# A change to a kernel

A Trainium2 kernel in raw Bass. Each change is traced through the code before it is run; then its result is given, and at the end why.

## The inputs

From the reference program:

~~~python
D_MODEL = 1024
BATCH = 1
SEQ = 1024
DEPTH = 1
DEC_BATCH = 8
DEC_SEQ = 1
PAST_LEN = 1024
PAGE_SIZE = 128
N_HEADS = 8
HEAD_DIM = 64
D_ATTN = N_HEADS * HEAD_DIM
IDX_HEADS = 4
IDX_DIM = 64
TOPK_MAX = 256
Q_BLOCK = 128
SSM_WIDTH = 512
GROUP_CH = 16
N_GROUPS = SSM_WIDTH // GROUP_CH
STATE_DIM = 64
D_FF = 2816
NORM_EPS = 1e-6
NEG_BIG = -1e30
PROJ_SIZES = (D_ATTN, D_ATTN, D_ATTN, IDX_HEADS * IDX_DIM, IDX_DIM, IDX_HEADS, SSM_WIDTH, 2 * D_MODEL)
PROJ_DIM = sum(PROJ_SIZES)
PROJ_SPLITS = [int(s) for s in np.cumsum(PROJ_SIZES)[:-1]]
kernel_name = "dsa_s5_gated_macaron_step"
~~~

The reference program's inputs, by name, type and shape:

~~~text
x_prompt: float32 [1, 1024, 1024]
x_sample: float32 [8, 1, 1024]
cache_k: float32 [1, 80, 128, 8, 64]
cache_v: float32 [1, 80, 128, 8, 64]
cache_kidx: float32 [1, 80, 128, 64]
state_ssm_re: float32 [1, 8, 32, 64]
state_ssm_im: float32 [1, 8, 32, 64]
page_table: int32 [8, 8]
g_ffn1: float32 [1, 1024]
w1_gate: float32 [1, 1024, 2816]
w1_up: float32 [1, 1024, 2816]
w1_down: float32 [1, 2816, 1024]
g_mix: float32 [1, 1024]
w_in: float32 [1, 1024, 4420]
a_re: float32 [1, 32, 64]
a_im: float32 [1, 32, 64]
log_dt: float32 [1, 32]
b_re: float32 [1, 32, 64, 16]
b_im: float32 [1, 32, 64, 16]
c_re: float32 [1, 32, 16, 64]
c_im: float32 [1, 32, 16, 64]
d_skip: float32 [1, 512]
w_glu: float32 [1, 512, 512]
b_glu: float32 [1, 512]
w_pa: float32 [1, 512, 1024]
w_pb: float32 [1, 512, 1024]
w_out: float32 [1, 1024, 1024]
g_ffn2: float32 [1, 1024]
w2_gate: float32 [1, 1024, 2816]
w2_up: float32 [1, 1024, 2816]
w2_down: float32 [1, 2816, 1024]
g_final: float32 [1024]
~~~

## The kernel

This version passes the check below. Parts that the changes do not touch are left out, as marked.

~~~python
from collections import namedtuple
from contextlib import ExitStack
import numpy as np
import concourse.bass as bass
from concourse import mybir
F32 = mybir.dt.float32
F32R = mybir.dt.float32r
I32 = mybir.dt.int32
U32 = mybir.dt.uint32
ALU = mybir.AluOpType
ACT = mybir.ActivationFunctionType
AX = mybir.AxisListType
P = 128
D = 1024
KD = D // P
TP, TS = 1024, 8
T = TP + TS
NCH = 3
CH = T // NCH
# ... lines 20 to 24 left out
class Space:
    pass
def record(name, fields):
# ... lines 28 to 34 stand in the diff
            if n >= 3:
                act.wait_ge(s.sum, s.was.sum + n - 2)
            nc.scalar.activation(m.sg[:, n % 3, :], m.x[:, k, cols(c)], ACT.Square).then_inc(s.sq, 1)
    squares(0)
# ... lines 39 to 44 stand in the diff
            n = c * KD + k
            act.wait_ge(s.xn, s.was.xn + n + 1)
            nc.scalar.activation(m.xn[:, k, 0, cols(c)], m.hf[:, n % 3, :], ACT.Copy).then_inc(s.hi, 1)
def norm_pe(nc, pe, m, s):
    for n in range(NCH * KD):
        c, k = divmod(n, KD)
        if c == 2 and k == 0:
            pe.wait_ge(s.var, s.was.var + 1)
# ... lines 53 to 55 left out
def norm_dve(nc, dve, m, s, gain):
    for c in range(NCH):
        dve.wait_ge(s.sum, s.was.sum + KD * (c + 1))
        nc.vector.tensor_scalar(m.rstd[:, 0, :], m.ps[:, 6 + c % 2, :CH], 1.0 / D, EPS, ALU.mult,
                                ALU.add).then_inc(s.var, 1)
        dve.wait_ge(s.std, s.was.std + c + 1)
        nc.vector.reciprocal(m.rstd[:, 2, :], m.rstd[:, 1, :]).then_inc(s.rs, 1)
        dve.wait_ge(s.rs, s.was.rs + c + 1)
        for k in range(KD):
            n = c * KD + k
            if n >= 3:
                dve.wait_ge(s.lo, s.was.lo + n - 2)
# ... lines 68 to 84 stand in the diff
                sp.wait_ge(s.wlo, s.was.wlo + 2 * f + half - 1)
            w = (w_gate, w_up)[half].rearrange("(k p) n -> p k n", p=P)
            sp.dma_start(m.wr[:, half, :].rearrange("p (k n) -> p k n", k=KD),
                         w[:, :, bass.ds(f * P, P)]).then_inc(s.wraw[half], 16)
    def down(p, skip_wait=False):
        for e in range(2):
# ... lines 91 to 97 stand in the diff
    with sp.Fori(0, (NPAIR - 1) // 2) as i:
        for q in range(2):
            p = 2 * i + 1 + q
# ... lines 101 to 112 stand in the diff
            if used:
                act.wait_ge(s.mul, s.was.mul + NCH * (f - 1) + c + 1)
            nc.scalar.activation(m.sg[:, c, :], m.ps[:, c, :CH], ACT.Silu).then_inc(s.silu, 1)
    def split_down(p, used=True):
        for e in range(2):
            act.wait_ge(s.draw[e], s.was.draw + 16 * (p + 1))
            if used:
                act.wait_ge(s.down, s.was.down + NCH * KD * p)
            nc.scalar.activation(m.dh[:, e, 0, :], m.dr[:, e, :], ACT.Copy).then_inc(s.dhi, 1)
    def pair(p, e0_used=True, last=False):
        f = 2 * p
# ... lines 124 to 145 stand in the diff
            nc.gpsimd.tensor_tensor(m.hh[:, slot, 1, cols(c)], m.hf[:, c, :],
                                    m.hh[:, slot, 0, cols(c)].bitcast(F32), ALU.subtract).then_inc(s.hlo, 1)
    def split_down(p):
        for e in range(2):
            pool.wait_ge(s.dhi, s.was.dhi + 2 * p + e + 1)
            nc.gpsimd.tensor_tensor(m.dh[:, e, 1, :], m.dr[:, e, :],
                                    m.dh[:, e, 0, :].bitcast(F32), ALU.subtract).then_inc(s.dlo, 1)
    def pair(p, par, last=False):
# ... lines 154 to 164 stand in the diff
        pair(2 * i + 2, 0)
    pair(NPAIR - 2, 1)
    pair(NPAIR - 1, 0, last=True)
def ffn_pe(nc, pe, m, s):
    def gate_up(f, e, used=True):
        pe.wait_ge(s.wlo, s.was.wlo + 2 * f + 2)
# ... lines 171 to 183 left out
    def down(p, par, used=True):
# ... lines 185 to 211 left out
    down(NPAIR - 1, 0)
def ffn_dve(nc, dve, m, s):
    def hidden(f, slot, used=True, reuse=True):
# ... lines 215 to 220 stand in the diff
                                    ALU.mult).then_inc(s.mul, 1)
            dve.wait_ge(s.mul, s.was.mul + NCH * f + c + 1)
            nc.vector.tensor_copy(m.hh[:, slot, 0, cols(c)], m.hf[:, c, :]).then_inc(s.hhi, 1)
    def accumulate(p):
        for n in range(NCH * KD):
            o, c = divmod(n, NCH)
            dve.wait_ge(s.down, s.was.down + NCH * KD * p + n + 1)
# ... lines 228 to 247 left out
NORM_ADDS = dict(sq=NCH * KD, sum=NCH * KD, var=NCH, std=NCH, rs=NCH, xn=NCH * KD, hi=NCH * KD, lo=NCH * KD)
FFN_ADDS = dict(whi=2 * NF, wlo=2 * NF, gate=NCH * NF, up=NCH * NF, silu=NCH * NF, mul=NCH * NF, hhi=NCH * NF,
# ... lines 250 to 253 left out
    s["wraw"] = [sem(f"{name}_gate_landed"), sem(f"{name}_up_landed")]
    s["draw"] = [sem(f"{name}_down_even_landed"), sem(f"{name}_down_odd_landed")]
    return s
def after_uses(s, norms, ffns):
    was = {n: norms * c for n, c in NORM_ADDS.items()} | {n: ffns * c for n, c in FFN_ADDS.items()}
    return record("FfnSems", s | {"was": record("Counts", was)})
def ffn_memory(sb, m, name):
    m.wh = sb(f"{name}_weights_split", [P, 4, 2, KD * P], F32R)
    m.wr = sb(f"{name}_weights_raw", [P, 2, KD * P])
# ... lines 263 to 268 left out
N_HEADS, HD = 8, 64
D_ATTN = N_HEADS * HD
IDX_HEADS, IDX = 4, 64
TOPK = 256
SSM_W = 512
C_Q, C_K, C_V = 0, D_ATTN, 2 * D_ATTN
C_QI = 3 * D_ATTN
C_KI = C_QI + IDX_HEADS * IDX
C_U = C_KI + IDX + IDX_HEADS
C_G = C_U + SSM_W
NB = TP // P
NEG = -1e30
TAKEN = -3e38
GROUPS = (("ki", C_KI, IDX + IDX_HEADS, 1), ("qi", C_QI, P, 2), ("q", C_Q, P, 4), ("k", C_K, P, 4),
# ... lines 283 to 292 left out
def mix_memory(sb, m):
    m.qT = sb("q_T", [P, 4, T])
    m.kT = sb("k_T", [P, 4, T])
    m.qiT = sb("q_index_T", [P, 2, T])
    m.kiw = sb("k_index_and_weights_T", [P, T])
    m.ki2 = sb("k_index_T_high", [P, T])
    m.score = sb("scores", [P, SCORE_COLS])
    m.wi = sb("index_weights", [P, NB, IDX_HEADS])
    m.top8 = sb("top8", [P, 8])
    m.smp_i = sb("sample_index_rows", [TS, IDX_HEADS * IDX + IDX_HEADS])
    m.bias01 = sb("bias_of_first_blocks", [P, 2 * P])
def proj_memory(sb, m):
    m.ph = sb("in_weights_split", [P, 2, 2, KD * P], F32R)
    m.pr = sb("in_weights_raw", [P, 2, KD * P])
    m.tmp = sb("projected", [P, 2, T])
# ... lines 308 to 314 stand in the diff
        if units <= 2:
            for j in range(units):
                body(name, j, (f + j) % 2, f + j)
# ... lines 318 to 322 left out
def run_units(engine, body, after=lambda name: None):
    for name in each_unit(engine, body):
        after(name)
TOKEN_MAJOR = ("ki", "q", "k", "v", "u")
TMAJ_BEFORE = {}
_n = 0
for _name, _, _, _units in GROUPS:
    TMAJ_BEFORE[_name] = _n
# ... lines 331 to 360 stand in the diff
            act.wait_ge(s.score, IDX_HEADS * (NB - 2))
        for c in range(NCH):
            act.wait_ge(s.mm, NCH * u + c + 1)
            src = m.ps[:width, 3 * par + c, :CH]
            if name in ("q", "k"):
                to = m.qT if name == "q" else m.kT
                nc.scalar.activation(to[:, bass.ds(j, 1), cols(c)].rearrange("p a t -> p (a t)"), src, ACT.Copy)
# ... lines 368 to 376 left out
    def turn_out(name, j, par, u):
        width = IDX if name == "ki" else P
# ... lines 379 to 381 left out
        for half in range(2):
            act.wait_ge(s.tr, 3 * n + half + 1)
            if name == "u":
                dst = m.stage[:].rearrange("p b n -> p (b n)").rearrange("p (g r c) -> p g r c", g=8, r=8)
                dst = dst[:, :, 4 * half:4 * half + 4, :]
                src = m.ps[:, 6 + half, :].rearrange("p (r g c) -> p g r c", r=4, g=8)
            else:
                dst = m.stage[:, 4 * half:4 * half + 4, :width]
                src = m.ps[:, 6 + half, :].rearrange("p (b n) -> p b n", b=4)[:, :, :width]
# ... lines 391 to 401 left out
        act.dma_start(smp[:, c0], m.stage_s[:, :width]).then_inc(s.dram, 16)
    def after(name):
        if name == "ki":
            act.wait_ge(s.ev, NCH)
            act.dma_start(m.ki2[IDX:2 * IDX, :], m.kiw[0:IDX, :]).then_inc(s.ki_copied, 16)
            act.wait_ge(s.wi_T, 1)
            nc.scalar.activation(m.wi[:].rearrange("p b h -> p (b h)"), m.ps[:, 6, :NB * IDX_HEADS],
# ... lines 409 to 414 stand in the diff
            act.wait_ge(s.wi, 3)
            act.dma_start(o.qi_s, m.smp_i[:, :2 * P]).then_inc(s.smp_out, 16)
            act.dma_start(o.wi_s, m.smp_i[:, 2 * P:]).then_inc(s.smp_out, 16)
            for n, (b, h) in enumerate((b, h) for b in range(2, NB) for h in range(IDX_HEADS)):
                w = (b + 1) * P
                act.wait_ge(s.dots, n + 1)
                if n >= 2:
                    act.wait_ge(s.score, n - 1)
# ... lines 423 to 440 stand in the diff
        width = dict((g[0], g[2]) for g in GROUPS)[name]
        static = isinstance(u, int)
        pe.wait_ge(s.lo, u + 1)
        if not (static and u < 2):
            pe.wait_ge(s.ev, NCH * (u - 1))
        if name == "q":
            pe.wait_ge(s.relu, IDX_HEADS * (NB - 2))
# ... lines 448 to 458 left out
    def turn(name, j, par, u):
        width = IDX if name == "ki" else P
        n = u - FIRST[name] + TMAJ_BEFORE[name]
        src = m.kiw[:, :] if name == "ki" else m.tmp[:, par, :]
# ... lines 463 to 483 left out
    def after(name):
# ... lines 485 to 492 left out
        for n, (b, h) in enumerate((b, h) for b in range(2, NB) for h in range(IDX_HEADS)):
            lo = (h % 2) * IDX
# ... lines 495 to 497 left out
            for k0 in range(0, (b + 1) * P, 512):
                k1 = min(k0 + 512, (b + 1) * P)
                mm = nc.tensor.matmul(m.ps[:, 4 + 2 * (n % 2) + k0 // 512, :k1 - k0],
                                      m.qiT[lo:lo + IDX, h // 2, b * P:(b + 1) * P],
# ... lines 502 to 507 stand in the diff
        w = (b + 1) * P
        sc = m.score[:, SCORE_AT[b]:SCORE_AT[b] + w]
        dve.wait_ge(s.relu, n + 1)
        if h == 0:
            nc.vector.tensor_scalar(sc, m.tmp[:, n % 2, :w], m.wi[:, b, 0:1], None,
                                    ALU.mult).then_inc(s.score, 1)
        else:
            dve.wait_ge(s.score, n)
            nc.vector.scalar_tensor_tensor(out=sc, in0=m.tmp[:, n % 2, :w], scalar=m.wi[:, b, h:h + 1],
                                           in1=sc, op0=ALU.mult, op1=ALU.add).then_inc(s.score, 1)
    dve.wait_ge(s.score, IDX_HEADS * (NB - 2))
    for b in range(2, NB):
        diag = m.score[:, SCORE_AT[b] + b * P:SCORE_AT[b] + (b + 1) * P]
        nc.vector.tensor_tensor(diag, diag, m.bias01[:, P:], ALU.add).then_inc(s.chain, 1)
    dve.wait_ge(s.chain, NB - 2)
# ... lines 523 to 529 stand in the diff
    def issued(self, instruction):
        instruction.then_inc(self.sem, 1)
        self.n += 1
        return self.n
    def done(self, *instructions):
        for x in instructions:
            self.issued(x)
        self.engine.wait_ge(self.sem, self.n)
# ... lines 538 to 540 left out
def best_keys(nc, dve, steps, m, groups, k, work):
    V = nc.vector
# ... lines 543 to 546 left out
    found, cand, flip, bit, top, reach = (m.sel_i[:, q, :] for q in range(6))
# ... lines 548 to 616 left out
        steps.done(V.tensor_tensor_scan(out=place, data0=equal, data1=equal, initial=0.0, op0=ALU.add,
                                        op1=ALU.bypass))
        steps.done(V.scalar_tensor_tensor(out=equal, in0=place, scalar=need[:, q:q + 1], in1=equal,
                                          op0=ALU.is_le, op1=ALU.mult))
        steps.done(V.scalar_tensor_tensor(out=t, in0=t, scalar=lim, in1=equal, op0=ALU.is_gt, op1=ALU.add))
# ... lines 622 to 629 left out
def att_pe(nc, pe, m, s, samples):
    def qk(n):
        b, h = STEPS[n]
        lo = (h % 2) * HD
        if n >= 2:
            pe.wait_ge(s.biased, n - 1)
        for k0 in range(0, (b + 1) * P, 512):
            k1 = min(k0 + 512, (b + 1) * P)
# ... lines 638 to 650 left out
    def pv(n):
        b, h = STEPS[n]
        lo = (h % 2) * HD
# ... lines 654 to 670 left out
def att_dve(nc, dve, m, s, samples):
# ... lines 672 to 693 left out
    def low(n):
        b, h = STEPS[n]
        lo = (h % 2) * HD
# ... lines 697 to 709 left out
def att_act(nc, act, m, s, samples):
# ... lines 711 to 724 left out
    def high(n):
        b, h = STEPS[n]
        lo = (h % 2) * HD
# ... lines 728 to 739 left out
PAGE = 128
PAST = TP
# ... lines 742 to 756 stand in the diff
AT_OUT = AT_PV + PV_EVERY * TS
def smp_memory(sb, m):
    m.kidx = sb("past_k_index", [P, TS, PER_ROW, IDX])
    m.newi = sb("new_index_rows", [TS, IDX_HEADS + 1, IDX])
    m.sm8 = sb("new_small", [TS, 32 + IDX_HEADS * IDX])
def smp_views(m):
# ... lines 763 to 777 stand in the diff
    m.of = take(4 * TS).rearrange("p (j b) -> p j b", j=4)
# ... lines 779 to 785 stand in the diff
    rows = cache.rearrange("n (r q) c -> (n r) (q c)", q=PER_ROW)
# ... lines 787 to 794 stand in the diff
    sp.dma_start(m.newi[:, IDX_HEADS, :], o.ki_s).then_inc(s.small_out, 16)
    sp.dma_start(m.newi[:, :IDX_HEADS, :].rearrange("p h d -> p (h d)"), o.qi_s).then_inc(s.small_out, 16)
    sp.dma_start(m.sm8[:, 0:IDX_HEADS], o.wi_s).then_inc(s.small_out, 16)
    sp.wait_ge(s.ln_out, 1)
    sp.dma_start(o.ln_s, m.sm8[:, 16:24]).then_inc(s.small, 16)
    sp.wait_ge(s.small, 16)
    sp.dma_start(m.s64[:, 4, :], o.ln_s.rearrange("(a b) c -> a (b c)", a=1)
                 .to_broadcast([P, TS * N_HEADS])).then_inc(s.ln_in, 16)
def smp_pool(nc, pool, m, s, i):
    G = nc.gpsimd
    steps = Steps(pool, s.tree)
# ... lines 806 to 814 stand in the diff
        while n > 1:
# ... lines 816 to 823 stand in the diff
    pool.wait_ge(s.total, 1)
    G.partition_all_reduce(m.s64[:, 3, :], m.s64[:, 2, :], P, bass.bass_isa.ReduceOp.add).then_inc(s.pc, 1)
# ... lines 826 to 831 stand in the diff
        c[0] += 1
        ins.then_inc(s.c, 1)
        dve.wait_ge(s.c, c[0])
    V = nc.vector
    S = lambda n: m.s64[:, n, :]
    S2 = lambda n: m.s64[:, n, :].rearrange("p (b h) -> p b h", b=TS)
    by_page = [P, TS, PER_ROW, N_HEADS]
    per_head = lambda n: m.s64[:, n, :].rearrange("p (b a h) -> p b a h", b=TS, a=1).to_broadcast(by_page)
    def new_keys():
        dve.wait_ge(s.small_out, 96)
        ip = m.sm8[:, 32:].rearrange("p (h d) -> p h d", h=IDX_HEADS)
        link(V.tensor_tensor(ip, m.newi[:, :IDX_HEADS, :],
                             m.newi[:, IDX_HEADS:, :].to_broadcast([TS, IDX_HEADS, IDX]), ALU.mult))
        link(V.tensor_reduce(m.sm8[:, 4:8], ip, AX.X, ALU.add))
        link(V.tensor_scalar(m.sm8[:, 4:8], m.sm8[:, 4:8], 0.0, None, ALU.max))
        link(V.tensor_tensor(m.sm8[:, 4:8], m.sm8[:, 4:8], m.sm8[:, 0:4], ALU.mult))
# ... lines 848 to 872 stand in the diff
            dve.wait_ge(s.top, 2 * r + 1)
            V.match_replace(out=m.row, in_to_replace=m.sm8[:, 24:32], in_values=m.row,
                            imm_value=TAKEN).then_inc(s.top, 1)
            dve.wait_ge(s.top, 2 * r + 2)
    def mask():
        link(V.tensor_scalar(m.row, m.row, TAKEN / 2, NEG, ALU.is_gt, ALU.mult))
        dve.sem_inc(s.rows, 1)
        V.tensor_scalar(m.sm8[:, 16:24], m.sm8[:, 8:16], HD ** -0.5, m.row[:, NK - 1:NK], ALU.mult,
                        ALU.add).then_inc(s.ln_out, 1)
    def maxima():
# ... lines 883 to 890 left out
    def subtract():
# ... lines 892 to 897 left out
    def probabilities():
# ... lines 899 to 903 left out
        V.tensor_tensor(m.pn, m.s64[:TS, 5, :].rearrange("p (b h) -> p b h", b=TS),
                        m.ident[:TS, :TS, None].to_broadcast([TS, TS, N_HEADS]), ALU.mult).then_inc(s.ready, 1)
    def outputs():
        dve.wait_ge(s.vmm, TS)
        pv = m.ps[:, 7, P:P + 4 * TS * 2].rearrange("p (b j e) -> p j b e", j=4, e=2)
        for e in range(2):
            r = slice(64 * e, 64 * e + 64)
# ... lines 911 to 944 stand in the diff
            out = m.ps[:, 7, P + 8 * b + 2 * j:P + 8 * b + 2 * j + 2]
            for g in range(PER_ROW):
                nc.tensor.matmul(out, m.page[:, b % 2, g, j * P:(j + 1) * P], m.lg[:, b, g, 2 * j:2 * j + 2],
                                 start=(g == 0), stop=False)
            mm = nc.tensor.matmul(out, m.vnew[:, j * P:(j + 1) * P], m.pn[:, b, 2 * j:2 * j + 2],
# ... lines 950 to 958 stand in the diff
    return before
def smp_act(nc, act, m, s):
    def before(n):
        if n == AT_SOFT + 1:
            act.wait_ge(s.ready, 1)
            lg = m.lg.rearrange("p b j h -> p (b j h)")
            nc.scalar.activation(lg, lg, ACT.Exp).then_inc(s.exp, 1)
            nc.scalar.activation(m.s64[:, 5, :], m.s64[:, 5, :], ACT.Exp).then_inc(s.exp, 1)
    return before
NG, GC, NS = 32, 16, 64
L = 8
NCK = TP // L
NI = NG // 2
HI = NI // 2
# ... lines 973 to 1001 left out
    m.rows = sb("parameter_rows", [NI, 3, P])
# ... lines 1003 to 1056 left out
def ssm_act(nc, act, m, s):
# ... lines 1058 to 1095 left out
    for h in range(8):
        j, half = h // 2, h % 2
# ... lines 1098 to 1119 left out
    mm = nc.tensor.matmul
# ... lines 1121 to 1196 left out
        j, half = h // 2, h % 2
# ... lines 1198 to 1226 left out
def ssm_dve(nc, dve, m, s):
    V = nc.vector
    cnt = [0]
    def done(*ins):
        for x in ins:
            x.then_inc(s.c, 1)
        cnt[0] += len(ins)
        dve.wait_ge(s.c, cnt[0])
# ... lines 1235 to 1252 left out
    pr = lambda n: m.ps[:, 0, n * NI:(n + 1) * NI]
# ... lines 1254 to 1264 left out
    src = k("dti")
    for part in TWO_PI:
        done(V.scalar_tensor_tensor(out=k("r"), in0=k("n"), scalar=-part, in1=src, op0=ALU.mult, op1=ALU.add))
        src = k("r")
# ... lines 1269 to 1282 left out
        top = [x.to_broadcast([P, NI, n]) for x in pw(n, n + 1)]
# ... lines 1284 to 1295 left out
    sh = [P, NI, L, GC]
# ... lines 1297 to 1300 left out
    sh = [P, NI, L + 1, GC]
# ... lines 1302 to 1311 left out
    for h in range(2):
        il = slice(h * HI, (h + 1) * HI)
        E = lambda a, b: [m.E[:, q, :, a:b] for q in range(2)]
# ... lines 1315 to 1323 left out
        S = [m.ps[:, 4 * h + 2 * q:4 * h + 2 * q + 2, :].rearrange("p a (i n) -> p (a i) n", n=NCK) for q in range(2)]
# ... lines 1325 to 1362 left out
    m.wh = sb("branch_weights_split", [P, 2, 2, KD * P], F32R)
    m.wr = sb("branch_weights_raw", [P, 2, KD * P])
# ... lines 1365 to 1391 left out
    def split(t):
        e = t % 2
        act.wait_ge((s.raw0, s.raw1)[e], 32 * (t // 2 + 1))
        if t >= 2:
            act.wait_ge(s.b, NCH * (t - 1))
        nc.scalar.activation(m.wh[:, e, 0, :], m.wr[:, e, :], ACT.Copy).then_inc(s.hi, 1)
# ... lines 1398 to 1414 left out
    def split(t):
        pool.wait_ge(s.hi, t + 1)
        nc.gpsimd.tensor_tensor(m.wh[:, t % 2, 1, :], m.wr[:, t % 2, :], m.wh[:, t % 2, 0, :].bitcast(F32),
                                ALU.subtract).then_inc(s.lo, 1)
# ... lines 1419 to 1484 left out
IO_SEMS = ("x_in0", "x_in1", "turned", "kept", "gain_in", "gain_T", "gains", "const", "sq", "sum", "var", "std",
# ... lines 1486 to 1491 left out
        rows = P if b < NB else TS
        if b >= 2:
            sp.wait_ge(s.turned, 2 * (b - 1))
        src = i.x_prompt[b * P:(b + 1) * P, :] if b < NB else i.x_sample
        sp.dma_start(m.xin[:rows, b % 2, :], src).then_inc((s.x_in0, s.x_in1)[b % 2], 16)
def in_pe(nc, pe, m, s):
# ... lines 1498 to 1500 left out
    for b in range(NB + 1):
        rows = P if b < NB else TS
# ... lines 1503 to 1512 left out
def in_act(nc, act, m, s):
    act.wait_ge(s.gain_T, 1)
    nc.scalar.activation(m.gains[:], m.ps[:, 7, :4 * KD], ACT.Copy).then_inc(s.gains, 1)
    for b in range(NB + 1):
        rows = P if b < NB else TS
# ... lines 1518 to 1529 left out
def fin_act(nc, act, m, s, o):
# ... lines 1531 to 1538 left out
    for b in range(NB + 1):
        rows = P if b < NB else TS
# ... lines 1541 to 1546 left out
def fin_pe(nc, pe, m, s):
# ... lines 1548 to 1556 left out
    for b in range(NB + 1):
        rows = P if b < NB else TS
# ... lines 1559 to 1577 left out
def fin_sp(nc, sp, m, s, i, o):
    for b in range(NB + 1):
        rows = P if b < NB else TS
        sp.wait_ge(s.staged, 2 * b + 2)
        dst = o.y_prompt[b * P:(b + 1) * P, :] if b < NB else o.y_sample
# ... lines 1583 to 1594 left out
def build_layer(nc, i, o):
    with ExitStack() as stack:
        def sem(name):
            return stack.enter_context(nc.semaphore(name))
# ... lines 1599 to 1610 left out
        base = Space()
# ... lines 1612 to 1623 left out
        base.ps = stack.enter_context(nc.psum_tensor("ps", [P, 8, 512], F32))
# ... lines 1625 to 1630 left out
        m_f1, m_f2, m_mix, m_out, m_fin = (space() for _ in range(5))
# ... lines 1632 to 1648 left out
        s_io = sems("io", IO_SEMS)
        s_ffn = ffn_sems(sem, "ffn")
        s_mix = sems("mix", MIX_SEMS)
# ... lines 1652 to 1655 left out
        s_f1, s_nm, s_f2 = after_uses(s_ffn, 0, 0), after_uses(s_ffn, 1, 1), after_uses(s_ffn, 2, 1)
# ... lines 1657 to 1662 left out
        def _(sp):
            in_sp(nc, sp, m_in, s_io, i)
            rows = PAGE // PER_ROW
            for j in range(N_PAGES):
                sp.dma_start(base.pages[rows * j:rows * (j + 1), :],
# ... lines 1668 to 1678 stand in the diff
            barrier(sp, 5)
            ssm_sp(nc, sp, m_ssm, s_ssm, i, o)
            barrier(sp, 6)
# ... lines 1682 to 1700 stand in the diff
            ssm_act(nc, act, m_ssm, s_ssm)
# ... lines 1702 to 1708 stand in the diff
        @block.vector
        def _(dve):
            nc.vector.memset(base.ones[:], 1.0).then_inc(s_io.const, 1)
            rows = PAGE // PER_ROW
            dve.wait_ge(s_io.table, 16 * N_PAGES)
            dve.wait_ge(s_io.iota, 1)
            steps = Steps(dve, s_io.steps)
# ... lines 1716 to 1738 left out
            fin_dve(nc, dve, m_fin, s_io)
        @block.gpsimd
        def _(pool):
            nc.gpsimd.memset(base.ident[:], 0.0).then_inc(s_io.const, 1)
            pool.wait_ge(s_io.const, 2)
            nc.gpsimd.affine_select(out=base.ident[:], in_=base.ident[:], compare_op=ALU.not_equal, fill=1.0,
# ... lines 1745 to 1751 stand in the diff
            pool.wait_ge(s_io.leave, 1)
            nc.gpsimd.affine_select(out=m_mix.bias01[:, P:], in_=m_mix.bias01[:, P:], compare_op=ALU.is_ge, fill=NEG,
                                    base=0, pattern=[[-1, P]], channel_multiplier=1)
# ... lines 1755 to 1761 stand in the diff
            smp_pool(nc, pool, m_mix, s_smp, i)
            barrier(pool, 5)
            ssm_pool(nc, pool, m_ssm, s_ssm)
# ... lines 1765 to 1771 stand in the diff
        def _(pe):
            in_pe(nc, pe, m_in, s_io)
            barrier(pe, 1)
            norm_pe(nc, pe, m_f1, s_f1)
            ffn_pe(nc, pe, m_f1, s_f1)
# ... lines 1777 to 1843 left out
    for name, shape in OUTS:
# ... lines 1845 to 1848 left out
~~~

## The check

Each version is built for the chip and then run in the instruction-level simulator with its race detector on. The run must end, and the outputs must be finite and agree with the reference within bounds. A version can fail by a data race, a semaphore race, a deadlock, NaN or inf, wrong values, a read of memory that it has not written, or a refusal by the build. The simulator fills memory that was never written with NaN and refuses most reads of bytes that still belong to an earlier tile.

## Change 1, to the kernel above

~~~diff
--- before.py
+++ after.py
@@ -28,7 +28,7 @@
     return namedtuple(name, list(fields))(**fields)
 def cols(c):
     return slice(c * CH, (c + 1) * CH)
-def norm_act(nc, act, m, s):
+def norm_act(nc, act, m, s, first_weights):
     def squares(c):
         for k in range(KD):
             n = c * KD + k
@@ -39,6 +39,8 @@
     for c in range(NCH):
         if c + 1 < NCH:
             squares(c + 1)
+        if c == 0:
+            first_weights()
         act.wait_ge(s.var, s.was.var + c + 1)
         nc.scalar.activation(m.rstd[:, 1, :], m.rstd[:, 0, :], ACT.Sqrt).then_inc(s.std, 1)
         for k in range(KD):
@@ -68,17 +70,14 @@
             nc.vector.scalar_tensor_tensor(out=m.hf[:, n % 3, :], in0=m.x[:, k, cols(c)],
                                            scalar=gain[:, k:k + 1], in1=m.rstd[:, 2, :],
                                            op0=ALU.mult, op1=ALU.mult).then_inc(s.xn, 1)
-def norm_pool(nc, pool, m, s):
+def norm_pool(nc, pool, m, s, first_weights):
+    first_weights()
     for n in range(NCH * KD):
         c, k = divmod(n, KD)
         pool.wait_ge(s.hi, s.was.hi + n + 1)
         nc.gpsimd.tensor_tensor(m.xn[:, k, 1, cols(c)], m.hf[:, n % 3, :],
                                 m.xn[:, k, 0, cols(c)].bitcast(F32), ALU.subtract).then_inc(s.lo, 1)
-def ffn_sp(nc, sp, m, s, w_gate, w_up, w_down, first_wait):
-    def load_unit(f, half, static):
-        u = 2 * f + half if static is None else static
-        w = (w_gate, w_up)[half]
-        return u, w
+def ffn_sp(nc, sp, m, s, w_gate, w_up, w_down):
     def gate_up(f, skip_wait=False):
         for half in range(2):
             if not skip_wait:
@@ -91,7 +90,6 @@
             if not skip_wait:
                 sp.wait_ge(s.dlo, s.was.dlo + 2 * p + e - 1)
             sp.dma_start(m.dr[:, e, :], w_down[bass.ds((2 * p + e) * P, P), :]).then_inc(s.draw[e], 16)
-    first_wait(sp)
     gate_up(0, True)
     gate_up(1)
     down(0, True)
@@ -101,12 +99,12 @@
             gate_up(2 * p)
             gate_up(2 * p + 1)
             down(p)
+def ffn_act_split(nc, act, m, s, f, e, half, used=True):
+    act.wait_ge(s.wraw[half], s.was.wraw + 16 * (f + 1))
+    if used:
+        act.wait_ge(s.up, s.was.up + NCH * (f - 1))
+    nc.scalar.activation(m.wh[:, 2 * e + half, 0, :], m.wr[:, half, :], ACT.Copy).then_inc(s.whi, 1)
 def ffn_act(nc, act, m, s):
-    def split_unit(f, e, half, used=True):
-        act.wait_ge(s.wraw[half], s.was.wraw + 16 * (f + 1))
-        if used:
-            act.wait_ge(s.up, s.was.up + NCH * (f - 1))
-        nc.scalar.activation(m.wh[:, 2 * e + half, 0, :], m.wr[:, half, :], ACT.Copy).then_inc(s.whi, 1)
     def silu(f, used=True):
         for c in range(NCH):
             act.wait_ge(s.gate, s.was.gate + NCH * f + c + 1)
@@ -124,22 +122,20 @@
         for e in range(2):
             if not (last and e):
                 for half in range(2):
-                    split_unit(f + e + 1, (e + 1) % 2, half, e0_used or e)
+                    ffn_act_split(nc, act, m, s, f + e + 1, (e + 1) % 2, half, e0_used or e)
             silu(f + e, e0_used or e)
         split_down(p, e0_used)
-    for half in range(2):
-        split_unit(0, 0, half, False)
     pair(0, False)
     with act.Fori(0, (NPAIR - 1) // 2 - 1) as i:
         pair(2 * i + 1)
         pair(2 * i + 2)
     pair(NPAIR - 2)
     pair(NPAIR - 1, last=True)
+def ffn_pool_split(nc, pool, m, s, f, e, half):
+    pool.wait_ge(s.whi, s.was.whi + 2 * f + half + 1)
+    nc.gpsimd.tensor_tensor(m.wh[:, 2 * e + half, 1, :], m.wr[:, half, :],
+                            m.wh[:, 2 * e + half, 0, :].bitcast(F32), ALU.subtract).then_inc(s.wlo, 1)
 def ffn_pool(nc, pool, m, s):
-    def split_unit(f, e, half):
-        pool.wait_ge(s.whi, s.was.whi + 2 * f + half + 1)
-        nc.gpsimd.tensor_tensor(m.wh[:, 2 * e + half, 1, :], m.wr[:, half, :],
-                                m.wh[:, 2 * e + half, 0, :].bitcast(F32), ALU.subtract).then_inc(s.wlo, 1)
     def hidden(f, slot):
         for c in range(NCH):
             pool.wait_ge(s.hhi, s.was.hhi + NCH * f + c + 1)
@@ -154,11 +150,9 @@
         for e in range(2):
             if not (last and e):
                 for half in range(2):
-                    split_unit(2 * p + e + 1, (e + 1) % 2, half)
+                    ffn_pool_split(nc, pool, m, s, 2 * p + e + 1, (e + 1) % 2, half)
             hidden(2 * p + e, 2 * par + e)
         split_down(p)
-    for half in range(2):
-        split_unit(0, 0, half)
     pair(0, 0)
     with pool.Fori(0, (NPAIR - 1) // 2 - 1) as i:
         pair(2 * i + 1, 1)
@@ -215,6 +209,8 @@
         for c in range(NCH):
             dve.wait_ge(s.silu, s.was.silu + NCH * f + c + 1)
             dve.wait_ge(s.up, s.was.up + NCH * f + c + 1)
+            if not used:
+                dve.wait_ge(s.lo, s.was.lo + NCH * KD)
             if used:
                 dve.wait_ge(s.hlo, s.was.hlo + NCH * (f - 1) + c + 1)
             nc.vector.tensor_tensor(m.hf[:, c, :], m.sg[:, c, :], m.ps[:, NCH + c, :CH],
@@ -308,7 +304,7 @@
     m.stage = sb("token_major", [P, 8, P])
     m.stage_s = sb("token_major_samples", [TS, P])
 MIX_SEMS = ("hi", "lo", "mm", "ev", "tr", "tev", "staged", "ki_copied", "wi_T", "wi", "smp_T", "smp_out", "dots", "relu",
-            "score", "chain", "steps", "gate_out", "dram", "raw0", "raw1")
+            "score", "chain", "steps", "gate_out", "dram", "bcast", "rows", "turned", "taken", "link", "raw0", "raw1")
 def each_unit(engine, body):
     for name, _, _, units in GROUPS:
         f = FIRST[name]
@@ -331,30 +327,31 @@
     if _name in TOKEN_MAJOR:
         _n += _units
 N_TMAJ = _n
-def proj_sp(nc, sp, m, s, w_in, o):
+def proj_sp(nc, sp, m, s, w_in, o, x_away):
     w = w_in.rearrange("(k p) n -> p k n", p=P)
     col = {g[0]: g[1] for g in GROUPS}
     raw = (s.raw0, s.raw1)
     def load(name, j, par, u):
+        if name == "qi" and j == 1:
+            x_away()
         width = dict((g[0], g[2]) for g in GROUPS)[name]
         if not (isinstance(u, int) and u < 2):
             sp.wait_ge(s.lo, u - 1)
         sp.dma_start(m.pr[:, par, :].rearrange("p (k n) -> p k n", k=KD)[:, :, :width],
                      w[:, :, bass.ds(j * P + col[name], width)]).then_inc(raw[par], 16)
     run_units(sp, load)
-def proj_act(nc, act, m, s, o):
-    raw = (s.raw0, s.raw1)
-    def split(u, par, width=P):
-        act.wait_ge(raw[par], 8 * (u - par) + 16)
-        if not (isinstance(u, int) and u < 2):
-            act.wait_ge(s.mm, NCH * (u - 1))
-        src = m.pr[:, par, :].rearrange("p (k n) -> p k n", k=KD)[:, :, :width]
-        dst = m.ph[:, par, 0, :].rearrange("p (k n) -> p k n", k=KD)[:, :, :width]
-        nc.scalar.activation(dst, src, ACT.Copy).then_inc(s.hi, 1)
+def proj_act_split(nc, act, m, s, u, par, width=P):
+    act.wait_ge((s.raw0, s.raw1)[par], 8 * (u - par) + 16)
+    if not (isinstance(u, int) and u < 2):
+        act.wait_ge(s.mm, NCH * (u - 1))
+    src = m.pr[:, par, :].rearrange("p (k n) -> p k n", k=KD)[:, :, :width]
+    dst = m.ph[:, par, 0, :].rearrange("p (k n) -> p k n", k=KD)[:, :, :width]
+    nc.scalar.activation(dst, src, ACT.Copy).then_inc(s.hi, 1)
+def proj_act(nc, act, m, s, s_io, o):
     def unit(name, j, par, u):
         width = dict((g[0], g[2]) for g in GROUPS)[name]
         if not (isinstance(u, int) and u == N_UNITS - 1):
-            split(u + 1, 1 - par)
+            proj_act_split(nc, act, m, s, u + 1, 1 - par)
         out = {"ki": lambda c: m.kiw[:width, cols(c)],
                "qi": lambda c: m.qiT[:, j, cols(c)]}.get(name, lambda c: m.tmp[:, par, cols(c)])
         if name == "q":
@@ -409,6 +406,12 @@
                                  ACT.Copy, scale=(IDX_HEADS * IDX) ** -0.5).then_inc(s.wi, 1)
             nc.scalar.activation(m.smp_i[:, 2 * P:], m.ps[:TS, 6, 2 * P:2 * P + IDX_HEADS],
                                  ACT.Copy, scale=(IDX_HEADS * IDX) ** -0.5).then_inc(s.wi, 1)
+        if name == "k":
+            act.wait_ge(s.smp_out, 32)
+            act.wait_ge(s_io.x_away, 16)
+            for dst, src in ((m.wib, o.wi_s), (m.qib, o.qi_s)):
+                act.dma_start(dst, src.rearrange("(a b) c -> a (b c)", a=1)
+                              .to_broadcast([P, dst.shape[1]])).then_inc(s.bcast, 16)
         if name == "qi":
             act.wait_ge(s.smp_T, 1)
             nc.scalar.activation(m.smp_i[:, :2 * P], m.ps[:TS, 7, :2 * P], ACT.Copy).then_inc(s.wi, 1)
@@ -423,18 +426,20 @@
                 nc.scalar.activation(m.tmp[:, n % 2, :w],
                                      m.ps[:, 4 + 2 * (n % 2):6 + 2 * (n % 2), :]
                                      .rearrange("p a n -> p (a n)")[:, :w], ACT.Relu).then_inc(s.relu, 1)
-    split(0, 0, IDX + IDX_HEADS)
     run_units(act, unit, after)
     act.wait_ge(s.dram, 32 * N_TMAJ)
     act.wait_ge(s.smp_out, 32)
     act.wait_ge(s.gate_out, 16 * 2 * KD)
+def proj_pool_split(nc, pool, m, s, name, par, u):
+    width = dict((g[0], g[2]) for g in GROUPS)[name]
+    pool.wait_ge(s.hi, u + 1)
+    v = [x.rearrange("p (k n) -> p k n", k=KD)[:, :, :width]
+         for x in (m.ph[:, par, 1, :], m.pr[:, par, :], m.ph[:, par, 0, :])]
+    nc.gpsimd.tensor_tensor(v[0], v[1], v[2].bitcast(F32), ALU.subtract).then_inc(s.lo, 1)
 def proj_pool(nc, pool, m, s):
     def unit(name, j, par, u):
-        width = dict((g[0], g[2]) for g in GROUPS)[name]
-        pool.wait_ge(s.hi, u + 1)
-        v = [x.rearrange("p (k n) -> p k n", k=KD)[:, :, :width]
-             for x in (m.ph[:, par, 1, :], m.pr[:, par, :], m.ph[:, par, 0, :])]
-        nc.gpsimd.tensor_tensor(v[0], v[1], v[2].bitcast(F32), ALU.subtract).then_inc(s.lo, 1)
+        if name != "ki":
+            proj_pool_split(nc, pool, m, s, name, par, u)
     run_units(pool, unit)
 def proj_pe(nc, pe, m, s, s_norm):
     def unit(name, j, par, u):
@@ -502,6 +507,7 @@
                                       keys[lo:lo + IDX, k0:k1], start=True, stop=True)
             mm.then_inc(s.dots, 1)
     run_units(pe, unit, after)
+    smp_pe_rows(nc, pe, m, s)
 def select_dve(nc, dve, m, s, s_io):
     dve.wait_ge(s.wi, 1)
     for n, (b, h) in enumerate((b, h) for b in range(2, NB) for h in range(IDX_HEADS)):
@@ -523,7 +529,8 @@
     dve.wait_ge(s_io.x_away, 16)
     tile = lambda b: m.score[:, SCORE_AT[b]:SCORE_AT[b] + (b + 1) * P]
     best_keys(nc, dve, Steps(dve, s.steps), m, ([tile(b) for b in (7, 4, 3)], [tile(b) for b in (6, 5, 2)]), TOPK,
-              m.x[:].rearrange("p k t -> p (k t)")[:, :2 * TP].rearrange("p (n w) -> p n w", n=2))
+              m.work)
+    smp_dve_scores(nc, dve, m, s, s_io)
 class Steps:
     def __init__(self, engine, sem):
         self.engine, self.sem, self.n = engine, sem, 0
@@ -742,15 +749,14 @@
 N_PAGES = PAST // PAGE
 PER_ROW = PAST // P
 NK = PAST + 1
-SMP_SEMS = ("small", "small_out", "bcast", "c", "pc", "tree",
-            "rows", "turned", "taken", "top", "found", "mask_T", "k0", "k1", "v0", "v1", "kdone", "ln_out", "ln_in",
+SMP_SEMS = ("small", "small_out", "qb_in", "ddots", "c", "pc", "tree",
+            "rows", "top", "found", "mask_T", "k0", "k1", "v0", "v1", "kdone", "ln_out", "ln_in",
             "peak", "exp", "total", "ready", "olo", "vmm")
 AT_NEW = 2
-AT_DOTS = AT_NEW + TS + 1
-AT_ROWS = AT_DOTS + 1
-AT_TOP = AT_ROWS + 1
+AT_TOP = AT_NEW + 1
 ROUNDS = 2
 AT_MASK = AT_TOP + TOPK // 8 // ROUNDS
+AT_KEYS = {6: 1, 11: 3, 15: 5, 19: 7}
 AT_SOFT = AT_MASK + 3
 AT_PV = AT_SOFT + 3
 PV_EVERY = 3
@@ -763,15 +769,17 @@
     x = m.x[:].rearrange("p k t -> p (k t)")
     m.page = x[:, :2 * PER_ROW * D_ATTN].rearrange("p (b j c) -> p b j c", b=2, j=PER_ROW)
     h = m.spare
+    ends = np.cumsum([2 * TP, TS * IDX_HEADS * IDX, PER_ROW * IDX_HEADS * IDX, TS * PER_ROW * IDX_HEADS,
+                      TS * PER_ROW, TS * IDX_HEADS]).tolist()
+    work, m.qib, m.iprod, dot, sk, m.wib = (x[:, a:b] for a, b in zip([0] + ends, ends))
+    m.work = work.rearrange("p (n w) -> p n w", n=2)
+    m.dot = dot.rearrange("p (b j h) -> p b j h", b=TS, j=PER_ROW)
+    m.sk = sk.rearrange("p (b j) -> p b j", b=TS)
     at = [0]
     def take(n, rows=P):
         at[0] += n
         return h[:rows, at[0] - n:at[0]]
     m.qb = take(TS * D_ATTN).rearrange("p (b c) -> p b c", b=TS)
-    m.iprod = take(PER_ROW * IDX_HEADS * IDX)
-    m.dot = take(TS * PER_ROW * IDX_HEADS).rearrange("p (b j h) -> p b j h", b=TS, j=PER_ROW)
-    m.sk = take(TS * PER_ROW).rearrange("p (b j) -> p b j", b=TS)
-    m.wib = take(TS * IDX_HEADS)
     m.kb = take(PER_ROW * TS).rearrange("p (j b) -> p j b", j=PER_ROW)
     m.lg = take(TS * PER_ROW * N_HEADS).rearrange("p (b j h) -> p b j h", b=TS, j=PER_ROW)
     m.s64 = take(8 * TS * N_HEADS).rearrange("p (n c) -> p n c", n=8)
@@ -779,7 +787,7 @@
     m.pn = take(TS * N_HEADS, TS).rearrange("p (b h) -> p b h", b=TS)
     m.vnew = take(D_ATTN, TS)
     assert at[0] <= KD * T
-    m.qib = m.qiT[:].rearrange("p j t -> p (j t)")[:, :TS * IDX_HEADS * IDX]
+    m.kprod = m.kidx[:].rearrange("p b j d -> p (b j d)")
     m.qkn = m.kiw[:TS, :2 * D_ATTN].rearrange("p (n c) -> p n c", n=2)
     m.row = m.ki2[:TS, :NK]
 def smp_load(pool, m, b, dst, cache, land):
@@ -787,8 +795,8 @@
     pool.indirect_dma_start(dst.rearrange("p q c -> p (q c)"), None, rows,
                             bass.IndirectOffsetOnAxis(ap=m.pages[:, b:b + 1].bitcast(U32), axis=0)).then_inc(land, 16)
 def smp_sp(nc, sp, m, s, i, o):
-    for dst, src in ((m.wib, o.wi_s), (m.qib, o.qi_s), (m.qb.rearrange("p b c -> p (b c)"), o.q_s)):
-        sp.dma_start(dst, src.rearrange("(a b) c -> a (b c)", a=1).to_broadcast([P, dst.shape[1]])).then_inc(s.bcast, 16)
+    sp.dma_start(m.qb.rearrange("p b c -> p (b c)"), o.q_s.rearrange("(a b) c -> a (b c)", a=1)
+                 .to_broadcast([P, TS * D_ATTN])).then_inc(s.qb_in, 16)
     sp.dma_start(m.qkn[:, 0, :], o.q_s).then_inc(s.small_out, 16)
     sp.dma_start(m.qkn[:, 1, :], o.k_s).then_inc(s.small_out, 16)
     sp.dma_start(m.vnew, o.v_s).then_inc(s.small_out, 16)
@@ -806,9 +814,9 @@
     page = lambda b: m.page[:, b % 2]
     for b in range(2):
         smp_load(pool, m, b, page(b), i.cache_k, (s.k0, s.k1)[b])
-    pool.wait_ge(s.bcast, 48)
-    for b in range(TS):
-        pool.wait_ge((s.k0, s.k1)[b % 2], 16 * (b // 2 + 1))
+    pool.wait_ge(s.qb_in, 16)
+    for b in range(0, TS, 2):
+        pool.wait_ge(s.k0, 16 * (b // 2 + 1))
         steps.done(G.tensor_tensor(page(b), page(b), m.qb[:, b:b + 1, :].to_broadcast([P, PER_ROW, D_ATTN]), ALU.mult))
         by_head = page(b).rearrange("p q (h d) -> p q h d", h=N_HEADS)
         n = HD // 2
@@ -816,8 +824,11 @@
             steps.done(G.tensor_tensor(by_head[:, :, :, :n], by_head[:, :, :, :n], by_head[:, :, :, n:2 * n], ALU.add))
             n //= 2
         steps.done(G.tensor_tensor(m.lg[:, b, :, :, None], by_head[:, :, :, :1], by_head[:, :, :, 1:2], ALU.add))
-        nxt, cache, land = (b + 2, i.cache_k, (s.k0, s.k1)) if b + 2 < TS else (b + 2 - TS, i.cache_v, (s.v0, s.v1))
-        smp_load(pool, m, nxt, page(b), cache, land[b % 2])
+        for n in (b, b + 1):
+            if n > b:
+                pool.wait_ge(s.ddots, b // 2 + 1)
+            nxt, cache, land = (n + 2, i.cache_k, (s.k0, s.k1)) if n + 2 < TS else (n + 2 - TS, i.cache_v, (s.v0, s.v1))
+            smp_load(pool, m, nxt, page(n), cache, land[n % 2])
     pool.sem_inc(s.kdone, 1)
     pool.wait_ge(s.peak, 1)
     G.partition_all_reduce(m.s64[:, 1, :], m.s64[:, 0, :], P, bass.bass_isa.ReduceOp.max).then_inc(s.pc, 1)
@@ -826,6 +837,33 @@
     for b in range(2, TS):
         pool.wait_ge(s.vmm, b - 1)
         smp_load(pool, m, b, page(b), i.cache_v, (s.v0, s.v1)[b % 2])
+def smp_dve_scores(nc, dve, m, s, s_io):
+    V = nc.vector
+    steps = Steps(dve, s.link)
+    dve.wait_ge(s_io.ki_in, 16 * TS)
+    dve.wait_ge(s.bcast, 32)
+    sh = [P, PER_ROW, IDX_HEADS, IDX]
+    prod = m.iprod.rearrange("p (q h d) -> p q h d", q=PER_ROW, h=IDX_HEADS)
+    for b in range(TS):
+        q = m.qib[:, b * IDX_HEADS * IDX:(b + 1) * IDX_HEADS * IDX].rearrange("p (a h d) -> p a h d", a=1, h=IDX_HEADS)
+        steps.done(V.tensor_tensor(prod, m.kidx[:, b, :, None, :].to_broadcast(sh), q.to_broadcast(sh), ALU.mult))
+        steps.done(V.tensor_reduce(m.dot[:, b], prod, AX.X, ALU.add))
+    steps.done(V.tensor_scalar(m.dot, m.dot, 0.0, None, ALU.max))
+    steps.done(V.tensor_tensor(m.dot, m.dot, m.wib.rearrange("p (b a h) -> p b a h", b=TS, a=1)
+                               .to_broadcast([P, TS, PER_ROW, IDX_HEADS]), ALU.mult))
+    V.tensor_reduce(m.sk, m.dot, AX.X, ALU.add).then_inc(s.rows, 1)
+    for r in range(2):
+        dve.wait_ge(s.turned, r + 1)
+        V.tensor_copy(m.row[:, :NK - 1].rearrange("s (p q) -> s q p", q=PER_ROW)[:, 4 * r:4 * r + 4, :],
+                      m.ps[:TS, 7, :].rearrange("s (q p) -> s q p", q=4)).then_inc(s.taken, 1)
+def smp_pe_rows(nc, pe, m, s):
+    pe.wait_ge(s.rows, 1)
+    for r in range(2):
+        if r:
+            pe.wait_ge(s.taken, 1)
+        for j in range(4 * r, 4 * r + 4):
+            mm = nc.tensor.transpose(m.ps[:TS, 7, (j % 4) * P:(j % 4 + 1) * P], m.sk[:, :, j], m.ident[:])
+        mm.then_inc(s.turned, 1)
 def smp_dve(nc, dve, m, s):
     c = [0]
     def link(ins):
@@ -848,25 +886,15 @@
         link(V.tensor_reduce(m.row[:, NK - 1:NK], m.sm8[:, 4:8], AX.X, ALU.add))
         link(V.tensor_tensor(m.qkn[:, 0, :], m.qkn[:, 0, :], m.qkn[:, 1, :], ALU.mult))
         link(V.tensor_reduce(m.sm8[:, 8:16], m.qkn[:, 0, :].rearrange("p (h d) -> p h d", h=N_HEADS), AX.X, ALU.add))
-    def index_dots(b):
-        if b == 0:
-            dve.wait_ge(s.bcast, 48)
-        sh = [P, PER_ROW, IDX_HEADS, IDX]
-        ip = m.iprod.rearrange("p (q h d) -> p q h d", q=PER_ROW, h=IDX_HEADS)
-        q = m.qib[:, b * IDX_HEADS * IDX:(b + 1) * IDX_HEADS * IDX].rearrange("p (a h d) -> p a h d", a=1, h=IDX_HEADS)
-        link(V.tensor_tensor(ip, m.kidx[:, b, :, None, :].to_broadcast(sh), q.to_broadcast(sh), ALU.mult))
-        link(V.tensor_reduce(m.dot[:, b], ip, AX.X, ALU.add))
-    def index_scores():
-        link(V.tensor_scalar(m.dot, m.dot, 0.0, None, ALU.max))
-        link(V.tensor_tensor(m.dot, m.dot, m.wib.rearrange("p (b a h) -> p b a h", b=TS, a=1)
-                             .to_broadcast([P, TS, PER_ROW, IDX_HEADS]), ALU.mult))
-        V.tensor_reduce(m.sk, m.dot, AX.X, ALU.add).then_inc(s.rows, 1)
-    def take_rows():
-        for r in range(2):
-            dve.wait_ge(s.turned, r + 1)
-            V.tensor_copy(m.row[:, :NK - 1].rearrange("s (p q) -> s q p", q=PER_ROW)[:, 4 * r:4 * r + 4, :],
-                          m.ps[:TS, 7, :].rearrange("s (q p) -> s q p", q=4)).then_inc(s.taken, 1)
-        dve.wait_ge(s.taken, 2)
+    def key_dots(b):
+        dve.wait_ge(s.k1, 16 * (b // 2 + 1))
+        if b == 1:
+            dve.wait_ge(s.qb_in, 16)
+        page = m.page[:, 1]
+        prod = m.kprod.rearrange("p (q c) -> p q c", q=PER_ROW)
+        V.tensor_tensor(prod, page, m.qb[:, b:b + 1, :].to_broadcast([P, PER_ROW, D_ATTN]), ALU.mult).then_inc(s.ddots, 1)
+        dve.wait_ge(s.ddots, b // 2 + 1)
+        link(V.tensor_reduce(m.lg[:, b], prod.rearrange("p q (h d) -> p q h d", h=N_HEADS), AX.X, ALU.add))
     def select(n):
         for r in range((n - AT_TOP) * ROUNDS, (n - AT_TOP + 1) * ROUNDS):
             V.max(m.sm8[:, 24:32], m.row).then_inc(s.top, 1)
@@ -911,34 +939,25 @@
             link(V.tensor_copy(m.of[r], pv[r, :, :, e]))
         link(V.tensor_copy(m.xn[:, :4, 0, TP:T], m.of))
         V.tensor_tensor(m.xn[:, :4, 1, TP:T], m.of, m.xn[:, :4, 0, TP:T].bitcast(F32), ALU.subtract).then_inc(s.olo, 1)
-    stages = {AT_NEW: new_keys, AT_DOTS: index_scores, AT_ROWS: take_rows, AT_MASK: mask, AT_SOFT: maxima,
+    stages = {AT_NEW: new_keys, AT_MASK: mask, AT_SOFT: maxima,
               AT_SOFT + 1: subtract, AT_SOFT + 2: totals, AT_PV: probabilities, AT_OUT: outputs}
     def before(n):
         if n in stages:
             stages[n]()
         elif AT_TOP <= n < AT_MASK:
             select(n)
-        elif AT_NEW < n <= AT_NEW + TS:
-            index_dots(n - AT_NEW - 1)
+        if n in AT_KEYS:
+            key_dots(AT_KEYS[n])
     return before
 def smp_pe(nc, pe, m, s):
-    def rows():
+    def biases():
         pe.wait_ge(s.rows, 1)
-        for r in range(2):
-            if r:
-                pe.wait_ge(s.taken, 1)
-            for j in range(4 * r, 4 * r + 4):
-                mm = nc.tensor.transpose(m.ps[:TS, 7, (j % 4) * P:(j % 4 + 1) * P], m.sk[:, :, j], m.ident[:])
-            mm.then_inc(s.turned, 1)
-    def biases():
-        pe.wait_ge(s.rows, 2)
         for j in range(PER_ROW):
             mm = nc.tensor.transpose(m.ps[:, 7, j * TS:(j + 1) * TS], m.row[:, j:NK - 1:PER_ROW],
                                      m.ident[:TS, :TS])
         mm.then_inc(s.mask_T, 1)
     def values(b):
         if b == 0:
-            pe.wait_ge(s.taken, 2)
             pe.wait_ge(s.ready, 2)
         pe.wait_ge((s.v0, s.v1)[b % 2], 16 * (b // 2 + 1))
         for j in range(4):
@@ -950,9 +969,7 @@
                                   start=False, stop=True)
         mm.then_inc(s.vmm, 1)
     def before(n):
-        if n == AT_ROWS:
-            rows()
-        elif n == AT_MASK:
+        if n == AT_MASK:
             biases()
         elif AT_PV <= n < AT_OUT and (n - AT_PV) % PV_EVERY == 0:
             values((n - AT_PV) // PV_EVERY)
@@ -1668,11 +1685,11 @@
                              i.page_table[:, j:j + 1].rearrange("b a -> a b").to_broadcast([rows, TS]),
                              allow_slow_non_contiguous=True).then_inc(s_io.table, 16)
             barrier(sp, 1)
-            ffn_sp(nc, sp, m_f1, s_f1, i.w1_gate, i.w1_up, i.w1_down, lambda e: None)
+            ffn_sp(nc, sp, m_f1, s_f1, i.w1_gate, i.w1_up, i.w1_down)
             barrier(sp, 2)
             barrier(sp, 3)
-            sp.dma_start(o.x_away, base.x[:].rearrange("p k t -> p (k t)")).then_inc(s_io.x_away, 16)
-            proj_sp(nc, sp, m_mix, s_mix, i.w_in, o)
+            proj_sp(nc, sp, m_mix, s_mix, i.w_in, o, lambda: sp.dma_start(
+                o.x_away, base.x[:].rearrange("p k t -> p (k t)")).then_inc(s_io.x_away, 16))
             barrier(sp, 4)
             sp.dma_start(m_mix.v[:], o.token_major["v"][0]).then_inc(s_att.v_in, 16)
             smp_sp(nc, sp, m_mix, s_smp, i, o)
@@ -1682,19 +1699,20 @@
             out_sp(nc, sp, m_out, s_out, i, o, lambda: sp.dma_start(
                 base.x[:].rearrange("p k t -> p (k t)"), o.x_away).then_inc(s_io.x_back, 16))
             barrier(sp, 7)
-            ffn_sp(nc, sp, m_f2, s_f2, i.w2_gate, i.w2_up, i.w2_down, lambda e: None)
+            ffn_sp(nc, sp, m_f2, s_f2, i.w2_gate, i.w2_up, i.w2_down)
             barrier(sp, 8)
             fin_sp(nc, sp, m_fin, s_io, i, o)
         @block.scalar
         def _(act):
             in_act(nc, act, m_in, s_io)
             barrier(act, 1)
-            norm_act(nc, act, m_f1, s_f1)
+            norm_act(nc, act, m_f1, s_f1, lambda: [
+                ffn_act_split(nc, act, m_f1, s_f1, 0, 0, half, False) for half in range(2)])
             ffn_act(nc, act, m_f1, s_f1)
             barrier(act, 2)
             barrier(act, 3)
-            norm_act(nc, act, m_mix, s_nm)
-            proj_act(nc, act, m_mix, s_mix, o)
+            norm_act(nc, act, m_mix, s_nm, lambda: proj_act_split(nc, act, m_mix, s_mix, 0, 0, IDX + IDX_HEADS))
+            proj_act(nc, act, m_mix, s_mix, s_io, o)
             barrier(act, 4)
             att_act(nc, act, m_mix, s_att, smp_act(nc, act, m_mix, s_smp))
             barrier(act, 5)
@@ -1702,7 +1720,8 @@
             barrier(act, 6)
             out_act(nc, act, m_out, s_out)
             barrier(act, 7)
-            norm_act(nc, act, m_f2, s_f2)
+            norm_act(nc, act, m_f2, s_f2, lambda: [
+                ffn_act_split(nc, act, m_f2, s_f2, 0, 0, half, False) for half in range(2)])
             ffn_act(nc, act, m_f2, s_f2)
             barrier(act, 8)
             fin_act(nc, act, m_fin, s_io, o)
@@ -1745,7 +1764,8 @@
                                     base=0, pattern=[[-1, P]], channel_multiplier=1).then_inc(s_io.const, 3)
             nc.gpsimd.iota(base.row_in_page[:], [[0, 1]], base=0, channel_multiplier=1).then_inc(s_io.iota, 1)
             barrier(pool, 1)
-            norm_pool(nc, pool, m_f1, s_f1)
+            norm_pool(nc, pool, m_f1, s_f1, lambda: [
+                ffn_pool_split(nc, pool, m_f1, s_f1, 0, 0, half) for half in range(2)])
             ffn_pool(nc, pool, m_f1, s_f1)
             barrier(pool, 2)
             nc.gpsimd.memset(m_mix.bias01[:], 0.0).then_inc(s_io.leave, 1)
@@ -1755,7 +1775,7 @@
             barrier(pool, 3)
             for b in range(TS):
                 smp_load(pool, m_mix, b, m_mix.kidx[:, b], i.cache_kidx, s_io.ki_in)
-            norm_pool(nc, pool, m_mix, s_nm)
+            norm_pool(nc, pool, m_mix, s_nm, lambda: proj_pool_split(nc, pool, m_mix, s_mix, "ki", 0, 0))
             proj_pool(nc, pool, m_mix, s_mix)
             pool.wait_ge(s_io.ki_in, 16 * TS)
             barrier(pool, 4)
@@ -1765,7 +1785,8 @@
             barrier(pool, 6)
             out_pool(nc, pool, m_out, s_out)
             barrier(pool, 7)
-            norm_pool(nc, pool, m_f2, s_f2)
+            norm_pool(nc, pool, m_f2, s_f2, lambda: [
+                ffn_pool_split(nc, pool, m_f2, s_f2, 0, 0, half) for half in range(2)])
             ffn_pool(nc, pool, m_f2, s_f2)
             barrier(pool, 8)
         @block.tensor
~~~

### Trace

1. Hunks in order.
- `norm_act` and `norm_pool` gain `first_weights`. The weight splits of FFN unit 0 and projection unit 0 move into the norm (`wh`, `ph`, `whi`, `wlo`, `hi`, `lo`).
- `ffn_sp` loses a dead helper and a no-op hook.
- `hidden` gains a wait on `s.lo`.
- `MIX_SEMS` gains `bcast, rows, turned, taken, link`. `SMP_SEMS` drops `bcast, turned, taken` and gains `qb_in, ddots`.
- The `x_away` DMA moves to the load of `qi` with j=1.
- `qib` and `wib` loads move to ACT after `"k"`. Their views, with `iprod`, `dot` and `sk`, move into `m.x`.
- Sample index scores and row transposes (bank 7) move before barrier 4.
- Odd-page key dots move from Pool to DVE, through `kprod` over `kidx`. The AT_ numbers shrink.

2. Does the early split deadlock the first FFN? ACT runs `squares(0)` and `squares(1)`, which need only PE sums. It then waits `wraw[half] >= 16`, and SP sends those after barrier 1 with `gate_up(0, True)`. Pool waits `whi >= 1, 2`, then writes `wlo`. SP `gate_up(1)` waits `wlo` at 2·1+half−1 = 1, 2, which Pool meets. PE sums of `squares(0)` and `squares(1)` need nothing from Pool. DVE at n=3 waits `lo >= 1`; Pool reaches that after its two splits, and ACT's `hi` follows. There is no cycle.

3. Are counts kept? `whi` and `wlo` receive units 0 and 1 once each. ACT `pair(0)` splits f=1 next and Pool's `pair(0, 0)` the same. For f2, `was.wraw` and `was.whi` come from the same record. The order of increments stays 0, 1, 2 and on.

4. What did the old position of the split imply? PE waited `wlo >= 2`, issued by Pool after every norm subtraction, so all of `xn` and all reads of `hf` came earlier. Now `wlo = 2` comes before them.
For `hf`, DVE writes `m.hf[:, c, :]` in `hidden(0)` while Pool may still read `hf[:, n % 3]`. The line `dve.wait_ge(s.lo, s.was.lo + NCH * KD)` asks for 24 in f1 and 48+24=72 in f2, the full totals, so this closes. It depends on the first `hidden` call being the unused one; that call is left out.
For `xn`, PE must wait for `lo` itself. Lines 171 to 183 of `gate_up` are left out. A per-chunk `lo` wait there would explain why `hidden` needs its full wait, but the printed lines do not show it.

5. Does the first SiLU overwrite squares that PE still sums? `silu(0)` waits `gate`, and the gate matmuls follow the norm sums on PE, whose matmuls complete in program order. Norm sums use banks 6 and 7, while `silu` and `up` read banks 0 to 5. Closed.

6. Projection: PE waits `s.lo >= u + 1`, and unit 0 no longer implies the norm. `proj_pe` has the parameter `s_norm`, whose use lies in left-out lines 448 to 458. `proj_pool` skips only `"ki"`, a one-unit group walked with Python integers, so `lo` reaches 1 in the norm and 2 at the first `qi`. SP had already been loading `pr` during this norm, so `pr` is not new there. ACT's wait for u=0 is 8·0+16 = 16.

7. Where is x saved? `if name == "qi" and j == 1` is u=2, reached once by a Python loop, and x does not change between barrier 3 and then. The norm only reads x, and so does the DMA. DVE waits `x_away >= 16` before `m.work`; ACT waits the same before writing `wib` and `qib`. Has the norm finished with x by then? ACT is past group `k`, whose matmuls depend on normalized columns. The first DVE write of x outside `work` comes after DVE's waits on `relu`, which ACT raises after its own norm.

8. Layout in x: ends are 2048, 4096, 6144, 6400, 6464, 6496, within 8·1032 = 8256. `work` is 2·1024, `qib` is 8·256=2048, `iprod` 8·256=2048, `dot` 256, `sk` 64, `wib` 32. ACT's DMAs during `best_keys` touch 2048:4096 and 6464:6496, disjoint from `work`. Closed by arithmetic.

9. Data for `qib`/`wib`: ACT's `after("qi")` issues two DMAs on `smp_out`, and `after("k")` waits 32, the full sum, before reading DRAM. The two broadcasts give 32 on `bcast`, and DVE waits 32. The Trainium skill's DMA page says only the full count shows landing; this wait uses it. `ki_in` is waited at 16·8.

10. Cycle around the rows? DVE finishes `best_keys` and needs ACT past `k`. ACT at `q` waits `score >= 24`, all issued earlier by DVE. PE reaches `smp_pe_rows` after all units; the printed waits of those units are on Pool and ACT. DVE's `rows` frees PE, `turned` frees DVE, `taken` frees PE. No cycle in printed lines.

11. Bank 7: `smp_pe_rows` has no wait on ACT's `turn_out` read of bank 7. After token-major `u` come the gate units (`C_G` last, 16 units, banks 0 to 5). PE waits `ev >= NCH * (u - 1)` there, and ACT, a strict FIFO engine by the Trainium skill's PSUM page, raises those after `turn_out`. That order rests on the gates being the last group, which the left-out GROUPS tail holds. Within the rows, PE r=1 waits `taken 1` and each DVE copy waits `turned`; the bank has one user at a time.

12. `row` is `ki2[:8]`. PE's earlier dots from `ki2` use rows 64 up and ended before `score = 24`. The removed `wait_ge(s.taken, 2)` on DVE and PE now falls to barrier 4, whose body is not printed; other phases also leave results across barriers.

13. Renewed semaphores: smp `rows` now gets one increment from `mask`, and `biases` waits 1. `ln_out` is unchanged. `qb_in` gets one DMA, 16, waited by Pool and DVE.

14. Key pages: Pool loads 0 and 1. At b=0 it loads 2 into slot 0, waits `ddots >= 1`, and loads 3 into slot 1. At b=4 it waits 3 and loads 7. At b=6 it loads value page 0 on `v0`, waits 4, and loads value page 1 on `v1`. DVE at n=6, 11, 15, 19 waits `k1` 16, 32, 48, 64: page 1, 3, 5, 7. The product ends before `ddots` rises, so refilling is ordered. `kdone` comes after `ddots = 4`; the last reduction into `lg` is linked on DVE at n=19, before `maxima` at 22.

15. `kprod`: `kidx` holds 8·8·64 = 4096 columns, the product 8·512 = 4096. Its last reader was DVE before barrier 4. Each reduction is waited by `link` before the next product. `lg[:, b]` is [P,8,8], matching the reduction over d. The operands are SBUF and F32, legal on DVE.

16. Stage numbers: AT_TOP 3, AT_MASK 3+16 = 19, AT_SOFT 22, AT_PV 25, AT_OUT 49. At n=19 `mask` runs and then `key_dots(7)`, through a separate `if`. PE's `biases` is also at 19, so both engines agree.

17. Weighing: no fault follows from printed lines. The riskiest new access is the DVE write of `hf` in the first `hidden`, closed by the added `s.lo` wait. What remains open is PE's own `lo` waits in the left-out parts of `ffn_pe` and `proj_pe`, and the strength of barrier 4; a race would be the likeliest failure. The forecast is a pass.

Verdict before the run: it passes the check (chance of passing: 77 in 100).

### Result

The version passed the check.

## Why change 1 passed

A near version failed with a data race:

~~~text
RaceCondition: Single-core race (core 0)
WRITE(f1_hidden) without proper synchronization with prior op READ(f1_hidden) which is Pool instruction #32, but this WRITE is only synchronized with Pool instructions through #31.
Prior Instruction I-6575 :  PL TensorTensor wait:S[ffn_hi]>=22 out=[dt.float32r@normed_split_set+12040:[[16512, 128], [1, 344]]] in=[dt.float32@f1_hidden_set:[[1032, 128], [1, 344]], dt.float32@normed_split_set+11008:[[16512, 128], [1, 344]]] op=AluOpType.subtract  update:S[ffn_lo]++1
[cut]
~~~

From that version to this one:

~~~diff
--- before.py
+++ after.py
@@ -210,4 +210,6 @@
             dve.wait_ge(s.silu, s.was.silu + NCH * f + c + 1)
             dve.wait_ge(s.up, s.was.up + NCH * f + c + 1)
+            if not used:
+                dve.wait_ge(s.lo, s.was.lo + NCH * KD)
             if used:
                 dve.wait_ge(s.hlo, s.was.hlo + NCH * (f - 1) + c + 1)
@@ -950,5 +952,5 @@
 def smp_pe(nc, pe, m, s):
     def biases():
-        pe.wait_ge(s.rows, 2)
+        pe.wait_ge(s.rows, 1)
         for j in range(PER_ROW):
             mm = nc.tensor.transpose(m.ps[:, 7, j * TS:(j + 1) * TS], m.row[:, j:NK - 1:PER_ROW],
~~~

The easiest place to break was the reuse of `m.hf`. Before the change, PE waited `wlo >= 2`, which Pool raised only after all 24 norm subtractions. Now `first_weights()` runs first in `norm_pool`, so `wlo` says nothing about those reads.

The near version lacked `dve.wait_ge(s.lo, s.was.lo + NCH * KD)` in `hidden`. Its message names Pool I-6575 with `ffn_hi>=22`, so n=21 (c=2, k=5): 5·2064 + 1032 + 688 = 12040, the printed offset. It reads `hf` slot 21 % 3 = 0, which `hidden` writes at c=0; the DVE writer is not named, so that pairing is likely. DVE's last norm wait, at n=23, is `lo >= 21`, which covers only up to n=20. That fits "through #31" against #32.

The added wait demands 24 in the first FFN and 72 in the second, covering n=21, 22 and 23. It is skipped when `used` is true; those units come later on DVE.

The rule comes from the message: a write on one engine needs synchronization with another engine's prior read of the same bytes. The engines run in parallel until a semaphore joins them, as the Trainium skill's architecture page states.

The trace in hindsight. The forecast was right. Step 4 decided it: it saw that `wlo = 2` had moved ahead of the norm subtractions and closed `hf` with the added wait, at 24 and 72. The near run confirms the hazard, and the pass with the line added confirms the line; the other hunk, the `rows` wait in `biases`, does not touch `hf`. 

Steps 4 and 6 rested on PE waits in left-out lines, step 11 on the tail of `GROUPS`, and step 12 on the unprinted barrier body. The pass settles these doubts for the simulator's check only; a chip was not run.

To carry over. When work is moved ahead of a loop on one engine, check which waits on its semaphore had also implied that the loop was finished, and find a new wait for every buffer reused on that strength.
